# A change to a kernel

A Trainium2 kernel in raw Bass. Each change is traced through the code before it is run; then its result is given, and at the end why.

## The inputs

From the reference program:

~~~python
D_MODEL = 1024
BATCH = 1
SEQ = 512
DEPTH = 2
GRID_W = 64
Q_BLOCK = 128
RET_CHUNK = 128
NORM_EPS = 1e-6
DIFF_HEADS = 4
DIFF_HEAD_DIM = 64
DIFF_V_DIM = 2 * DIFF_HEAD_DIM
DIFF_WIDTH = DIFF_HEADS * DIFF_V_DIM
PARTIAL_ROT_DIM = DIFF_HEAD_DIM // 4
PARTIAL_ROPE_THETA = 500000.0
RET_HEADS = 4
RET_KEY_DIM = 128
RET_VAL_DIM = 128
RET_WIDTH = RET_HEADS * RET_VAL_DIM
RET_ROPE_THETA = 10000.0
GQA_Q_HEADS = 8
GQA_KV_HEADS = 2
GQA_GROUP = GQA_Q_HEADS // GQA_KV_HEADS
GQA_HEAD_DIM = 64
GQA_WIDTH = GQA_Q_HEADS * GQA_HEAD_DIM
AXIAL_DIM = GQA_HEAD_DIM // 2
AXIAL_ROPE_THETA = 10000.0
N_BRANCHES = 3
BRANCH_WIDTH = 512
D_FF = 4 * D_MODEL
IN_COLS = 7424
CTX_LEN = 256
D_MIX = D_MODEL
F_GROUPS = 4
F_GROUP_DIM = 64
F_WIDTH = F_GROUPS * F_GROUP_DIM
MLA_HEADS = 8
QK_NOPE_DIM = 64
QK_ROPE_DIM = 32
V_HEAD_DIM = 64
MLA_WIDTH = MLA_HEADS * V_HEAD_DIM
Q_LORA_RANK = 256
KV_LORA_RANK = 128
CONV_WIDTH = D_MIX - F_WIDTH - MLA_WIDTH
CONV_KERNEL = 31
N_MOD = 6
EPS = 1e-6
def setup_inputs(seed=0):
    out = dict(first_inputs(seed))
    for name, value in second_inputs(seed + 1).items():
        if name != "x":
            out[name + "_2"] = value
    return out
def setup_inputs(seed=0):
    import zlib
    import numpy as np
    out = dict(_drawn_inputs(seed))
    spreads = {}
    factors = {'diff_q_norm': 5.298,
     'diff_k_norm': 5.998,
     'diff_subln': 5.267,
     'ret_group_norm': 7.385,
     'gqa_q_norm': 8.0,
     'gqa_k_norm': 8.0,
     'ctx_2': 8.0,
     'c_ctx_2': 3.646,
     'b_mod_2': 5.203,
     'norm1_g_2': 8.0,
     'q_norm_g_2': 8.0,
     'w_uq_2': 3.764,
     'kv_norm_g_2': 8.0,
     'b_dw_2': 33.455,
     'conv_ln_g_2': 8.0,
     'conv_ln_b_2': 39.998,
     'norm2_g_2': 3.433}
    for name, (base, spread) in spreads.items():
        noise = np.random.default_rng([zlib.crc32(name.encode()), seed]).standard_normal(out[name].shape)
        drawn = base * np.exp(spread * noise) if base else spread * noise
        out[name] = __import__('jax').numpy.asarray(drawn.astype(out[name].dtype))
    for name, factor in factors.items():
        out[name] = (out[name] * factor).astype(out[name].dtype)
    return out
~~~

## The kernel

This version passes the check below. Parts that the changes do not touch are left out, as marked.

~~~python
import math
from contextlib import ExitStack
import numpy as np
import concourse.bass as bass
from concourse import mybir
F32 = mybir.dt.float32
F32R = mybir.dt.float32r
ACT = mybir.ActivationFunctionType
ALU = mybir.AluOpType
AX = mybir.AxisListType
P = 128
SEQ = 512
CTX = 256
ALL = SEQ + CTX
D = 1024
KT = D // P
# ... lines 17 to 26 left out
QUARTERS = 4
RAW = 4
HI_AHEAD, LO_AHEAD = 3, 2
PARTS = 4
# ... lines 31 to 41 left out
MOD_COLS = 6 * KT
# ... lines 43 to 48 left out
class Step:
    def __init__(self, name, width=0, aux=None, branch=None, chunk=None, column=None, columns=None, d=None, dst=None,
                 gain=None, gate_reuse=None, h=None, hd=None, head=None, index=None, jt=None, kind=None, last=None,
                 layer=None, maps=None, n=None, norm=None, pair=None, part=None, qt=None, root=None, rope=None,
                 scale=None, score=None, slot=None, sq=None, t=None, table=None, tap=None, tile=None, tiles=None,
                 use=None, v=None, what=None):
        self.name, self.width = name, width
        self.aux, self.branch, self.chunk, self.column, self.columns, self.d = aux, branch, chunk, column, columns, d
        self.dst, self.gain, self.gate_reuse, self.h, self.hd, self.head = dst, gain, gate_reuse, h, hd, head
        self.index, self.jt, self.kind, self.last, self.layer, self.maps = index, jt, kind, last, layer, maps
        self.n, self.norm, self.pair, self.part, self.qt, self.root = n, norm, pair, part, qt, root
        self.rope, self.scale, self.score, self.slot, self.sq, self.t = rope, scale, score, slot, sq, t
# ... lines 61 to 63 left out
MOD_GROUP = 3
BRANCH_TILES = {"diff": (0, 1, 2, 3), "ret": (11, 8, 9, 10), "gqa": (4, 5, 6, 7)}
BRANCH_KINDS = "diff", "ret", "gqa"
RET_UNITS, RET_SCORES = (25, 30), (119.5, 134)
def head_schedule(layer, num):
    events, ends = [], []
    def put(at, name, **more):
        s = Step(name, **more)
# ... lines 72 to 84 stand in the diff
        at = end + 0.5
        if r.gain is not None:
            at = end + 1.5
            put(at, "head_norm", rope=r)
            put(at + 0.4, "head_root", rope=r)
            put(at + 0.9, "head_scale", rope=r)
            at += 2
        put(at, "rotate", rope=r)
        put(at + 0.4, "roped", rope=r)
    def value(end, kind, hd=None):
        s = put(end + 1.5, "value_turn", kind=kind, hd=hd)
        put(end + 1.9, "value_turned", head=s)
    def finish(at, att, kind, h):
        if kind == "ret":
            mean = put(at + 2, "ret_mean", head=att)
            put(at + 2.3, "ret_centred", head=mean)
            put(at + 2.6, "ret_square", head=att).mean = mean
        final = put(at + 3.6, "final", head=att)
        put(at + 4, "final_root", head=final)
# ... lines 104 to 133 left out
    for n, (kind, part) in enumerate(order):
# ... lines 135 to 151 left out
        at = UNIT_START + UNIT_SPACE * unit + 1.05
        starts.append([at, at + 0.3, at + UNIT_SPACE, at + UNIT_SPACE + 0.3])
    for at in RET_SCORES:
        starts.append([at + 1.4 * t for t in range(4)])
    for h, places in enumerate(starts):
        at = places[0]
        made = put(at - 3, "decay", h=h, layer=layer, hd=rets[h])
# ... lines 159 to 165 left out
    at = ends[-1]
# ... lines 167 to 177 left out
            s.head.chunk, s.head.tile = num["chunk"](), num["tile"]()
# ... lines 179 to 264 left out
            s.chunk, s.tile = num["chunk"](), num["tile"]()
# ... lines 266 to 281 left out
    width = SEQ if last else ALL
# ... lines 283 to 285 left out
    def chunk(use, column, slot=0):
# ... lines 287 to 357 left out
        elif s.name in ("fourier_map", "conv_map"):
# ... lines 359 to 415 left out
        last = {"value_turn": -1, "swish_tile": -1, "final": -1}
        self.layers = []
        for layer in range(DEPTH):
# ... lines 419 to 429 left out
        self.first_chunks, self.first_tiles = num["chunk"].n, self.context_tile
        mark, self.second = {}, []
        for layer in range(DEPTH):
# ... lines 433 to 444 left out
        for parts, after in ((self.layers, None), (self.second, self.final)):
# ... lines 446 to 448 left out
        self.chunks = num["chunk"].n
# ... lines 450 to 453 left out
                    chunk=n["chunk"].n, tile=n["tile"].n, norm=n["norm"]())
# ... lines 455 to 466 left out
        for at, ang in blocks:
# ... lines 468 to 490 left out
    for half in range(2):
# ... lines 492 to 502 left out
def build(nc, a, out):
    plan = Plan()
    ctx = ExitStack()
    with ctx:
# ... lines 507 to 510 left out
        whi = sb("whi", [P, RAW, 1024], F32R)
# ... lines 512 to 514 left out
        wlo = sb("wlo", [P, RAW, 1024], F32R)
# ... lines 516 to 527 left out
        uhi = sb("uhi", [P, KT, SEQ], F32R, one_scope)
        ulo = sb("ulo", [P, KT, SEQ], F32R, one_scope)
# ... lines 530 to 538 left out
        mhi, mlo = bhi[:, 0:KT], blo[:, 0:KT]
# ... lines 540 to 581 left out
        mod_raw = sb("mod_raw", [P, MOD_GROUP, KT, P], scope=merge_scope)
# ... lines 583 to 597 left out
        yhi = sb("yhi", [P, KT, ALL], F32R)
        ylo = sb("ylo", [P, KT, ALL], F32R)
# ... lines 600 to 613 left out
        u2hi = sb("u2hi", [P, KT, ALL], F32R)
        u2lo = sb("u2lo", [P, KT, ALL], F32R)
# ... lines 616 to 636 left out
        ps = ctx.enter_context(nc.psum_tensor("ps", [P, 8, 512], F32))
        AUX, SCORE, TURN, ATT = 2, 4, 6, 7
        TURNED, OUT = 4, 6
        raw_in = [sem(f"raw_in{r}") for r in range(RAW)]
        w_hi, w_split, chunk_done = sem("w_hi"), sem("w_split"), sem("chunk_done")
# ... lines 642 to 646 left out
        bank_evac = [sem(f"bank_evac{b}") for b in range(2)]
# ... lines 648 to 655 left out
        v_ready, hi_ready, lo_ready = sem("v_ready"), sem("hi_ready"), sem("lo_ready")
# ... lines 657 to 660 left out
        m_hi, m_lo, act_passed, dve_linked = sem("m_hi"), sem("m_lo"), sem("act_passed"), sem("dve_linked")
# ... lines 662 to 664 left out
        mod_in = [sem(f"mod_in{b}") for b in range(MOD_GROUP)]
        mod_made, mod_kept, mod_turned = sem("mod_made"), sem("mod_kept"), sem("mod_turned")
# ... lines 667 to 678 left out
        def bank_wait(eng, sems, n):
            if n >= 2:
                eng.wait_ge(sems[n % 2], n // 2)
# ... lines 682 to 686 left out
        def ring(n):
            return ps[:, 2 * (n % 2):2 * (n % 2) + 2, :].rearrange("p b c -> p (b c)")
        mid = ps[:, 4:6, :].rearrange("p b c -> p (b c)")
        def pieces(width, first=0):
            return [(lo, min(lo + 512, width)) for lo in range(first, width, 512)]
        @block.sync
        def _(sp):
            sp.dma_start(xrow[:, :, :], a["x"][0].rearrange("(t p) d -> p t d", p=P)).then_inc(x_in, 16)
            def rows(name, view, at=0, width=P):
                n = view.shape[0]
                sp.dma_start(prow[ROW[name]:ROW[name] + n, at:at + width], view).then_inc(param_in, 16)
# ... lines 698 to 705 left out
            for name in ("diff_q_norm", "diff_k_norm", "gqa_q_norm", "gqa_k_norm"):
                for half in range(2):
                    n += rows(name, a[name], 64 * half, 64)
# ... lines 709 to 711 left out
            for l in range(DEPTH):
                for i, name in enumerate(("ret_decay_fwd", "ret_decay_bwd")):
                    at = (2 * l + i) * RET_HEADS
                    sp.dma_start(drow[0:1, at:at + RET_HEADS], a[name][l:l + 1]).then_inc(param_in, 16)
                    n += 1
            assert n == PARAM_DMAS
            def slot(chunk):
                if chunk >= RAW:
                    sp.wait_ge(chunk_done, chunk - RAW + 1)
                return chunk % RAW
            def column_chunk(chunk, w, column):
                r = slot(chunk)
                sp.dma_start(wraw[:, r, :].rearrange("p (k c) -> p k c", c=P),
                             w[:, column:column + P].rearrange("(k p) c -> p k c", p=P)).then_inc(raw_in[r], 16)
            def mlp_chunks(first, w_in, w_out, w_mod=None):
                w1 = w_in.rearrange("(k p) c -> p k c", p=P)
                with sp.Fori(0, QUARTERS) as q:
                    for half in range(2):
                        with sp.Fori(0, KT // RAW) as i:
                            for n in range(RAW):
                                j = RAW * i + n
                                at = first + KT * half + n
                                r = at % RAW
                                sp.wait_ge(chunk_done, 2 * KT * q + RAW * i + (at - RAW + 1))
                                if half == 0:
                                    src = w1[:, :, bass.ds(P * KT * q + P * j, P)]
                                else:
                                    src = w_out[bass.ds(D * q, D), bass.ds(P * j, P)].rearrange("(k p) c -> p k c", p=P)
                                sp.dma_start(wraw[:, r, :].rearrange("p (k c) -> p k c", c=P), src)\
                                  .then_inc(raw_in[r], 16)
                                if w_mod is not None and n:
                                    c = P * MOD_GROUP * (2 * KT // RAW * q + i) + P * (MOD_GROUP * KT // RAW * half + n - 1)
                                    sp.dma_start(mod_raw[:, n - 1], w_mod[:, :, bass.ds(c, P)])\
                                      .then_inc(mod_in[n - 1], 16)
            halves = 0
            for s in plan.layers:
                l = s.layer
                def half_chunk(chunk, dst, first, second):
                    nonlocal halves
                    r = slot(chunk)
                    view = dst(wraw[:, r, :])
                    sp.dma_start(view[0], first).then_inc(half_in, 16)
                    halves += 1
                    sp.wait_ge(half_in, 16 * halves)
                    sp.dma_start(view[1], second).then_inc(raw_in[r], 16)
                for step in s.heads:
                    if step.name == "part" and step.index == 0:
                        whole = step.head
                        if whole.kind == "pair":
                            w, at = a["w_in"][l].rearrange("(k p) c -> p k c", p=P), whole.columns
                            half_chunk(whole.chunk, lambda x: [
                                x.rearrange("p (k two c) -> p k two c", two=2, c=64)[:, :, i] for i in range(2)],
                                w[:, :, at:at + 64], w[:, :, at + 256:at + 320])
                        else:
                            column_chunk(whole.chunk, a["w_in"][l], whole.columns)
                    elif step.name == "branch":
# ... lines 768 to 770 left out
                            half_chunk(step.chunk, lambda x: [
                                x[64 * g:64 * (g + 1)].rearrange("p (k c) -> p k c", c=2 * P) for g in range(2)], w[0], w[1])
                        else:
                            r = slot(step.chunk)
                            sp.dma_start(wraw[:, r, :].rearrange("p (k c) -> p k c", c=2 * P),
                                         w.rearrange("(k p) c -> p k c", p=P)).then_inc(raw_in[r], 16)
                    elif step.name == "gate":
                        column_chunk(step.chunk, a["w_in"][l], GATES + D * step.n + P * step.d)
                for j in range(KT):
                    column_chunk(s.out.chunk + j, a["w_out"][l], P * j)
                mlp_chunks(s.mlp.chunk, a["w_mlp_in"][l], a["w_mlp_out"][l],
                           a["w_mod_2"][l].rearrange("(k p) c -> p k c", p=P))
            first_in = [step for step in plan.second[0].mixer if step.name == "in"][:HI_AHEAD]
            for step in first_in:
                column_chunk(step.chunk, a["w_in_2"][0], step.column)
            sp.wait_ge(chunk_done, plan.first_chunks)
            for b in range(2):
                bank_done(sp, bank_evac, plan.first_tiles - 2 + b)
            sp.dma_start(crow[:, :, :], a["ctx_2"][0].rearrange("(t p) d -> p t d", p=P)).then_inc(second_in, 16)
            sp.dma_start(prow2[0:2 * MOD_COLS, 0, :], a["b_mod_2"].rearrange("l (k p) -> (l k) p", p=P))\
                .then_inc(second_in, 16)
            sp.dma_start(prow2[0:DEPTH * TAPS * 2, 1, :], a["w_dw_2"].rearrange("l t (k p) -> (l t k) p", p=P))\
                .then_inc(second_in, 16)
            sp.dma_start(mats2[:, :, :], a["mats2"].rearrange("m p c -> p m c")).then_inc(second_in, 16)
            sp.dma_start(dft_features[:, :], a["dft_features"]).then_inc(second_in, 16)
            sp.dma_start(mla_ropes[:, :, :], a["mla_ropes"].rearrange("m p c -> p m c")).then_inc(second_in, 16)
            for s in plan.second:
                l = s.layer
                if l:
                    before = plan.second[l - 1]
                    sp.wait_ge(chunk_done, before.out.chunk + 1)
                sp.dma_start(wuq[:, :, :], a["w_uq_2"][l].rearrange("(k p) c -> p k c", p=P)).then_inc(static_in, 16)
                sp.dma_start(wukv[:, :, :], a["w_ukv_2"][l].rearrange("p (h c) -> p h c", c=P)).then_inc(static_in, 16)
                sp.dma_start(wfour[:, :, :], a["w_fourier_2"][l].rearrange("(k p) c -> p k c", p=P))\
                    .then_inc(static_in, 16)
                sp.dma_start(wpw[:, :, :], a["w_pw2_2"][l].rearrange("(k p) c -> p k c", p=P)).then_inc(static_in, 16)
# ... lines 807 to 813 left out
                sp.wait_ge(chunk_done, last_in + 1)
                for i in range(2):
                    sp.dma_start(dft[:, i], a["dft_positions"][i].rearrange("(k p) c -> p k c", p=P)).then_inc(dft_in, 16)
# ... lines 817 to 819 left out
            sp.wait_ge(y_ready, KT)
            sp.dma_start(out[0].rearrange("(t p) d -> p t d", p=P), yrow[:, :, :]).then_inc(out_done, 16)
            sp.wait_ge(out_done, 16)
        @block.gpsimd
        def _(pool):
# ... lines 825 to 830 left out
            pool.wait_ge(chunk_done, plan.first_chunks)
            for b in range(2):
                bank_done(pool, bank_evac, plan.first_tiles - 2 + b)
            pool.wait_ge(mod_turned, 2 * KT // RAW * QUARTERS * DEPTH)
# ... lines 835 to 838 left out
        def _(pe):
            def chunk_product(bank, slot, width, tile, x_hi, x_lo, ks, part=None, split=None, ready=None):
                whs = whi[:, slot].rearrange("p (k c) -> p k c", c=width)[:, :, tile * P:(tile + 1) * P]
                wls = wlo[:, slot].rearrange("p (k c) -> p k c", c=width)[:, :, tile * P:(tile + 1) * P]
                n = len(ks)
                for i, k in enumerate(ks):
                    if part is not None and i not in part:
                        continue
                    if split is not None:
                        pe.wait_ge(lo_ready, split + k + 1)
                    if ready is not None and k in ready:
                        pe.wait_ge(*ready[k])
                    pe.matmul(bank, whs[:, i], x_hi[:, k], start=(i == 0), stop=False)
# ... lines 852 to 857 stand in the diff
                if k >= 2:
                    pe.wait_ge(h_in, k - 1)
                for t in range(4):
                    last = pe.transpose(ps[:, k % 2, P * t:P * (t + 1)], xrow[:, t, P * k:P * (k + 1)], ident[:, :])
                last.then_inc(x_turned, 1)
            pe.wait_ge(param_in, 16 * PARAM_DMAS)
            pe.transpose(ps[:, TURN, 0:P], prow[:, :], ident[:, :]).then_inc(par_turned, 1)
# ... lines 865 to 869 left out
            def norm(n):
                pe.wait_ge(sq_used, n.sq + n.tiles)
                bank_wait(pe, aux_free, n.aux)
                pe.matmul(ps[:, AUX + n.aux % 2], mats[:, 4, :], root[:, n.root % 2], start=True, stop=True)\
                    .then_inc(norm_summed, 1)
            def mod_product(b, group):
                pe.wait_ge(mod_in[b], 16 * group + 16)
                pe.wait_ge(mod_kept, MOD_GROUP * group + (b + 1))
                for half in range(2):
                    for lane in range(4):
                        k = 4 * half + lane
                        last = pe.matmul(ps[32 * lane:32 * (lane + 1), SCORE + b, 0:P], silu_parts[:, k, :],
                                         mod_raw[:, b, k], start=(half == 0), stop=(half == 1))
                last.then_inc(mod_made, 1)
            def mod_turn(group):
                pe.wait_ge(mod_kept, MOD_GROUP * group + 2 * MOD_GROUP)
                for c in range(MOD_GROUP):
                    last = pe.transpose(ps[:, ATT, P * c:P * (c + 1)], mod_rows[:, P * c:P * (c + 1)], ident[:, :])
                last.then_inc(mod_turned, 1)
            pe.wait_ge(silu_ready, 1)
            for s in plan.layers:
                norm(s.norm1)
                for step in s.heads:
                    if step.name in ("part", "project"):
                        whole, i = (step.head, step.index) if step.name == "part" else (step, PARTS - 1)
                        if i == 0:
                            pe.wait_ge(w_split, whole.chunk + 1)
                            bank_wait(pe, bank_evac, whole.tile)
                        last = chunk_product(ps[:, whole.tile % 2], whole.chunk % RAW, P, 0, uhi, ulo, range(KT),
                                             range(KT * i // PARTS, KT * (i + 1) // PARTS),
                                             s.norm1.v if whole.chunk == s.norm1.chunk else None)
                        if step.name == "project":
                            last.then_inc(chunk_done, 1)
                    elif step.name == "head_norm":
                        r = step.rope
                        pe.wait_ge(sq_ready, r.sq + 1)
                        bank_wait(pe, aux_free, r.sum_aux)
                        pe.matmul(ps[:, AUX + r.sum_aux % 2], mats[:, 3, :], sq[:, r.sq % 2], start=True, stop=True)\
                            .then_inc(sq_used, 1)
                    elif step.name == "rotate":
# ... lines 910 to 914 left out
                        bank_wait(pe, aux_free, r.rot_aux)
# ... lines 916 to 925 left out
                    elif step.name == "score":
                        pe.wait_ge(rope_done, step.ropes_done)
                        q, k = (gq[:, step.h], gk) if step.kind == "gqa" else (qb[:, step.hd % 2], kb[:, step.hd % 2])
                        for m in range(2):
                            bank_wait(pe, score_free, step.unit + m)
# ... lines 931 to 934 left out
                    elif step.name == "ret_score":
                        if step.jt == 0:
                            pe.wait_ge(rope_done, step.ropes_done)
                        bank_wait(pe, score_free, step.unit)
# ... lines 939 to 965 left out
                    elif step.name == "ret_mean":
                        pe.wait_ge(att_free, step.head.att + 1)
                        bank_wait(pe, aux_free, step.aux)
                        pe.matmul(ps[:, AUX + step.aux % 2], mats[:, 4, :], fo[:, :], start=True, stop=True)\
                            .then_inc(mean_done, 1)
                    elif step.name == "final":
                        pe.wait_ge(fsq_ready, step.head.final_sq + 1)
                        bank_wait(pe, aux_free, step.aux)
                        pe.matmul(ps[:, AUX + step.aux % 2], mats[:, 4, :], fsq[:, :], start=True, stop=True)\
                            .then_inc(fsq_used, 1)
                    elif step.name == "branch":
                        pe.wait_ge(w_split, step.chunk + 1)
                        pe.wait_ge(att_free if step.n == 2 else lo_ready, step.ready)
                        for t in range(2):
                            bank_wait(pe, aux_free, step.aux + t)
                            last = chunk_product(ps[:, AUX + (step.aux + t) % 2], step.chunk % RAW, 2 * P, t, bhi, blo,
                                                 BRANCH_TILES[BRANCH_KINDS[step.n]])
                        last.then_inc(chunk_done, 1)
                    elif step.name == "gate":
                        pe.wait_ge(w_split, step.chunk + 1)
                        bank_wait(pe, bank_evac, step.tile)
                        chunk_product(ps[:, step.tile % 2], step.chunk % RAW, P, 0, uhi, ulo, range(KT))\
                            .then_inc(chunk_done, 1)
                with pe.Fori(0, KT // RAW) as i:
                    for b in range(RAW):
                        chunk, tile = s.out.chunk + b, s.out.tile + b
                        pe.wait_ge(w_split, RAW * i + (chunk + 1))
                        pe.wait_ge(bank_evac[tile % 2], RAW // 2 * i + tile // 2)
# ... lines 994 to 1022 stand in the diff
                        pe.matmul(out[:, lo:hi], whs[:, k], x_hi[:, k, lo:hi], start=(k == 0), stop=False)
                    for lo, hi in pieces(width):
                        pe.matmul(out[:, lo:hi], whs[:, k], x_lo[:, k, lo:hi], start=False, stop=False)
                    for lo, hi in pieces(width):
                        last = pe.matmul(out[:, lo:hi], wls[:, k], x_hi[:, k, lo:hi], start=False, stop=(k == KT - 1))
                return last
            for b in range(2):
                bank_done(pe, bank_evac, plan.first_tiles - 2 + b)
            pe.wait_ge(second_in, 16 * SECOND_DMAS)
            for i in range(2):
                bank_wait(pe, bank_evac, plan.context_tile + i)
# ... lines 1034 to 1042 left out
            def wide_norm(n):
                pe.wait_ge(sq_used, n.sq + n.tiles)
                pe.wait_ge(mid_evac, n.aux)
                for lo, hi in pieces(n.width):
                    last = pe.matmul(mid[:, lo:hi], mats2[:, 0, :], root2[:, lo:hi], start=True, stop=True)
                last.then_inc(norm_summed, 1)
            for s in plan.second:
                wide_norm(s.norm1)
                pe.wait_ge(static_in, 64 * (s.layer + 1))
# ... lines 1052 to 1062 stand in the diff
                        bank_wait(pe, bank_evac, step.tile)
                        pe.matmul(ring(step.tile)[0:QK, 0:SEQ], mats2[0:QK, 1, 0:QK], vst2[0:QK, 1, 0:SEQ], start=True,
                                  stop=True).then_inc(ring_done, 1)
                    elif name == "rank_norm":
                        bank_wait(pe, bank_evac, step.tile)
                        for j in range(step.tiles):
                            pe.wait_ge(sq_ready, step.sq + j + 1)
                            for lo, hi in pieces(step.width):
# ... lines 1071 to 1073 left out
                    elif name == "fourier_features":
                        for t in range(2):
                            bank_done(pe, bank_evac, s.marks["fourier", t])
                        bank_wait(pe, bank_evac, step.tile)
# ... lines 1078 to 1084 left out
                    elif name == "fourier_positions":
                        pe.wait_ge(dft_in, 32 * (s.layer + 1))
                        for i in range(2 if s.last else 3):
                            bank_done(pe, bank_evac, s.marks["fourier_features", i])
                        bank_wait(pe, bank_evac, step.tile)
# ... lines 1090 to 1102 left out
                    elif name == "fourier_map":
                        for t in range(2):
                            bank_done(pe, bank_evac, s.marks["fourier_positions", t])
                        bank_wait(pe, bank_evac, step.tile)
# ... lines 1107 to 1112 left out
                    elif name == "values":
                        pe.wait_ge(rank_normed, s.marks["normed", "kv"])
                        bank_wait(pe, bank_evac, step.tile)
# ... lines 1116 to 1120 left out
                    elif name == "head_query":
                        pe.wait_ge(rank_normed, s.marks["normed", "q"])
                        bank_wait(pe, bank_evac, step.tile)
# ... lines 1124 to 1128 left out
                    elif name == "head_key":
                        bank_wait(pe, bank_evac, step.tile)
# ... lines 1131 to 1134 left out
                    elif name == "head_rotate":
                        bank_done(pe, bank_evac, step.source)
                        bank_wait(pe, bank_evac, step.tile)
                        pe.matmul(ring(step.tile)[0:QK, 0:SEQ], mats2[0:QK, 1, 0:QK], sq2[0:QK, 0, 0:SEQ], start=True,
                                  stop=True).then_inc(ring_done, 1)
                    elif name == "mla_peak":
                        if step.qt == 0:
                            pe.wait_ge(mla_rope, step.rope + 1)
                            pe.wait_ge(key_rope, s.layer + 1)
                            bank_done(pe, bank_evac, step.key_tile)
                        bank_wait(pe, bank_evac, step.tile)
# ... lines 1146 to 1156 left out
                    elif name == "mla_row":
                        pe.wait_ge(mla_column, step.log + 1)
                        bank_wait(pe, bank_evac, step.tile)
# ... lines 1160 to 1177 left out
                    elif name == "mla_attend":
                        k = step.index
                        if k == 0:
                            pe.wait_ge(mla_att_free, step.outs)
# ... lines 1182 to 1193 left out
                    elif name == "conv_mean":
                        pe.wait_ge(conv_summed, 2 * (step.conv + 1))
                        bank_wait(pe, bank_evac, step.tile)
# ... lines 1197 to 1202 left out
                    elif name == "conv_norm":
                        pe.wait_ge(conv_sq, step.conv + 1)
                        bank_wait(pe, bank_evac, step.tile)
# ... lines 1206 to 1210 left out
                    elif name == "conv_map":
                        pe.wait_ge(conv_out, s.layer + 1)
                        bank_wait(pe, bank_evac, step.tile)
                        for lo, hi in pieces(step.width):
# ... lines 1215 to 1218 left out
                made = {5: (mla_att_free, s.mixed_outs)}
                for t in range(2):
                    n = s.marks["conv_map", t]
                    made[6 + t] = (bank_evac[n % 2], n // 2 + 1)
                with pe.Fori(0, KT // RAW) as i:
                    for b in range(RAW):
                        chunk, tile = s.out.chunk + b, s.out.tile + b
                        pe.wait_ge(w_split, RAW * i + (chunk + 1))
                        pe.wait_ge(bank_evac[tile % 2], RAW // 2 * i + tile // 2)
# ... lines 1228 to 1245 stand in the diff
                n = plan.final_tile + j
                if j < 2:
                    bank_wait(pe, bank_evac, n)
                else:
                    pe.wait_ge(y_ready, j - 1)
                for t in range(4):
                    last = pe.transpose(ring(n)[:, P * t:P * (t + 1)], vst2[:, (plan.final.v + j) % 2, P * t:P * (t + 1)],
# ... lines 1253 to 1255 left out
        def _(act):
# ... lines 1257 to 1274 left out
            def weight_hi(chunk, turn=0):
                r = chunk % RAW
                act.wait_ge(raw_in[r], 16 * turn + (16 * (chunk // RAW) + 16))
                act.activation(whi[:, r], wraw[:, r], ACT.Copy).then_inc(w_hi, 1)
# ... lines 1279 to 1299 left out
            def squares(n, first, chunk, dst, src):
                def tile_square(i, b):
                    tile, slot = first + b, (n.sq + b) % 2
                    act.wait_ge(bank_evac[tile % 2], RAW // 2 * i + (tile // 2 + 1))
                    act.wait_ge(sq_used, RAW * i + (n.sq + b - 1))
                    act.sem_inc(act_passed, 1)
# ... lines 1306 to 1309 left out
                whole = KT // RAW - (chunk + KT + HI_AHEAD > plan.chunks)
# ... lines 1311 to 1318 left out
            def norm(n):
                act.wait_ge(norm_summed, n.norm + 1)
                root_of(n.root, n.aux, D, NORM_EPS, (v_ready, n.v + n.tiles))
                if n.chunk:
                    act.wait_ge(chunk_done, n.chunk)
                for j in range(n.tiles):
                    act.wait_ge(v_ready, n.v + j + 1)
                    act.activation(uhi[:, j], vst[:, (n.v + j) % 2], ACT.Copy).then_inc(hi_ready, 1)
# ... lines 1327 to 1330 left out
            for s in plan.layers:
                norm(s.norm1)
                for step in s.heads:
                    if step.name == "project":
                        act.wait_ge(chunk_done, step.chunk + 1)
# ... lines 1336 to 1389 left out
                    elif step.name == "attended":
# ... lines 1391 to 1394 left out
                        else:
# ... lines 1396 to 1399 left out
                            if step.earlier_split >= 0:
                                act.wait_ge(lo_ready, step.earlier_split + 1)
# ... lines 1402 to 1417 left out
                    elif step.name == "gate":
                        act.wait_ge(chunk_done, step.chunk + 1)
# ... lines 1420 to 1429 left out
                def up(q):
                    act.wait_ge(chunk_done, 2 * KT * q + s.mlp.chunk)
                    act.sem_inc(act_passed, 1)
                    with act.Fori(0, KT // RAW) as i:
                        for b in range(RAW):
                            tile = KT * q + RAW * i + (s.mlp.tile_m + b)
                            act.wait_ge(chunk_done, 2 * KT * q + RAW * i + (s.mlp.chunk + b + 1))
                            act.wait_ge(m_lo, tile + 1)
# ... lines 1438 to 1442 left out
                            act.sem_inc(act_passed, 1)
# ... lines 1444 to 1479 left out
            def wide_norm(n, shift=None):
                act.wait_ge(norm_summed, n.norm + 1)
                wide_root(n.root, mid[:, 0:n.width], (mid_evac, n.aux + 1), D, NORM_EPS, (v_ready, n.v + n.tiles))
                act.wait_ge(chunk_done, n.chunk)
# ... lines 1484 to 1498 left out
            for s in plan.second:
                l = s.layer
                wide_norm(s.norm1, (l, 0))
                for step in s.mixer:
                    name, w = step.name, step.width
                    if name == "in":
                        act.wait_ge(chunk_done, step.chunk + 1)
# ... lines 1506 to 1541 left out
                    elif name in ("fourier_map", "conv_map"):
                        act.wait_ge(ring_done, step.ring + 1)
                        tile = step.index if name == "fourier_map" else 6 + step.t
                        act.activation(yhi[:, tile, 0:w], ring(step.tile)[:, 0:w], ACT.Copy).then_inc(y_hi, 1)
# ... lines 1546 to 1585 left out
                    elif name == "mla_out":
# ... lines 1587 to 1589 left out
                        act.activation(yhi[lo:lo + 64, 2 + step.h // 2, 0:w], src[:, 0:w], ACT.Copy).then_inc(y_hi, 1)
# ... lines 1591 to 1610 left out
                def wide_up(q):
                    act.wait_ge(chunk_done, 2 * KT * q + s.mlp.chunk)
                    act.sem_inc(act_passed, 1)
                    with act.Fori(0, KT // RAW) as i:
                        for b in range(RAW):
                            tile = KT * q + RAW * i + (s.mlp.tile_m + b)
                            m = vst2[:, b % 2:b % 2 + 1, 0:s.width]
                            act.wait_ge(chunk_done, 2 * KT * q + RAW * i + (s.mlp.chunk + b + 1))
                            act.wait_ge(m_lo, tile + 1)
# ... lines 1620 to 1624 left out
                            act.sem_inc(act_passed, 1)
                            act.activation(yhi[:, bass.ds(RAW * i + b, 1), 0:s.width], m, ACT.Copy).then_inc(m_hi, 1)
# ... lines 1627 to 1641 left out
        def _(dve):
            dve.sem_inc(m_lo, 2)
# ... lines 1644 to 1674 left out
            dve.sem_inc(mod_kept, MOD_GROUP)
            def weight_lo(chunk, turn=0):
                dve.wait_ge(w_hi, RAW * turn + (chunk + 1))
                r = chunk % RAW
                dve.tensor_tensor(wlo[:, r], wraw[:, r], whi[:, r].bitcast(F32), ALU.subtract).then_inc(w_split, 1)
# ... lines 1680 to 1686 left out
            def rest(n, dst, hi, v=None):
                dve.wait_ge(hi_ready, n + 1)
                dve.tensor_tensor(dst, vst[:, n % 2] if v is None else v, hi.bitcast(F32), ALU.subtract).then_inc(lo_ready, 1)
# ... lines 1690 to 1696 left out
            def sum_square(n, total, squared, i, b):
                slot = (n.sq + b) % 2
# ... lines 1699 to 1701 left out
                dve.tensor_tensor(total, total, squared[:, slot, 0:n.width], ALU.add).then_inc(sq_used, 1)
# ... lines 1703 to 1705 left out
            def norm(n, gain):
                inverse_root(n.root)
                for j in range(n.tiles):
                    buffer_wait(dve, lo_ready, n.v + j)
# ... lines 1710 to 1718 left out
            for s in plan.layers:
                l = s.layer
                norm(s.norm1, ROW["attn_norm"] + KT * l)
                for step in s.heads:
# ... lines 1723 to 1826 left out
                    elif step.name == "gate":
# ... lines 1828 to 1836 left out
                        elif step.index == 2:
                            buffer_wait(dve, lo_ready, step.v)
# ... lines 1839 to 1841 left out
                total = clear_sum(s.norm2, root)
                with dve.Fori(0, KT // RAW) as i:
                    for b in range(RAW):
                        weight_lo(s.out.chunk + b + LO_AHEAD, i)
                        dve.wait_ge(chunk_done, RAW * i + (s.out.chunk + b + 1))
                        add_tile(s.out.tile + b, RAW * i + b)
                        sum_square(s.norm2, total, sq, i, b)
                norm(s.norm2, ROW["mlp_norm"] + KT * l)
                def mods(b, l, group):
                    made = 2 * KT // RAW * QUARTERS * l + group
                    if b < MOD_GROUP:
                        dve.wait_ge(mod_made, MOD_GROUP * made + (b + 1))
                        dve.tensor_copy(mod_rows[:, P * b:P * (b + 1)], ps[:, SCORE + b, 0:P]).then_inc(mod_kept, 1)
                    else:
                        dve.wait_ge(mod_turned, made + 1)
                        parts = ps[:, ATT, 0:MOD_GROUP * P].rearrange("p (c s x) -> p c x s", c=MOD_GROUP, x=32)
                        dve.tensor_reduce(mod[:, l, bass.ds(MOD_GROUP * group, MOD_GROUP), :], parts[:, :, 0:2, :],
                                          axis=AX.X, op=ALU.add)
                def quarter(q, n=None):
                    turn = 2 * KT // RAW * q
                    with dve.Fori(0, KT // RAW) as i:
                        for b in range(RAW):
                            weight_lo(s.mlp.chunk + b + LO_AHEAD, turn + i)
                            dve.wait_ge(m_hi, KT * q + RAW * i + (s.mlp.tile_m + b + 1))
                            dve.tensor_tensor(mlo[:, bass.ds(RAW * i + b, 1), :], mst[:, b % 2:b % 2 + 1],
                                              mhi[:, bass.ds(RAW * i + b, 1), :].bitcast(F32), ALU.subtract)\
                                .then_inc(m_lo, 1)
                            mods(b, l, turn + i)
                    total = clear_sum(n, root) if n else None
                    with dve.Fori(0, KT // RAW) as i:
                        for b in range(RAW):
                            weight_lo(s.mlp.chunk + KT + b + LO_AHEAD, turn + i)
                            dve.wait_ge(chunk_done, 2 * KT * q + RAW * i + (s.mlp.chunk + KT + b + 1))
                            add_tile(s.mlp.tile + b, RAW * i + b)
# ... lines 1876 to 1894 left out
            def wide_norm(n, l, which):
                r = wide_inverse_root(n.root, n.width)
                def rest(j):
# ... lines 1898 to 1902 left out
                    last.then_inc(lo_ready, 1)
                for j in range(n.tiles):
                    buffer_wait(dve, lo_ready, n.v + j)
# ... lines 1906 to 1925 left out
            for s in plan.second:
# ... lines 1927 to 2045 left out
                with dve.Fori(0, KT // RAW) as i:
                    for b in range(RAW):
                        weight_lo(s.out.chunk + b + LO_AHEAD, i)
                        dve.wait_ge(chunk_done, RAW * i + (s.out.chunk + b + 1))
# ... lines 2050 to 2052 left out
                def wide_up(q):
                    with dve.Fori(0, KT // RAW) as i:
                        for b in range(RAW):
                            weight_lo(s.mlp.chunk + b + LO_AHEAD, 2 * KT // RAW * q + i)
                            dve.wait_ge(m_hi, KT * q + RAW * i + (s.mlp.tile_m + b + 1))
                            dve.tensor_tensor(ylo[:, bass.ds(RAW * i + b, 1), 0:s.width],
                                              vst2[:, b % 2:b % 2 + 1, 0:s.width],
                                              yhi[:, bass.ds(RAW * i + b, 1), 0:s.width].bitcast(F32), ALU.subtract)\
                                .then_inc(m_lo, 1)
                def wide_down(q, i, b):
                    dve.wait_ge(chunk_done, 2 * KT * q + RAW * i + (s.mlp.chunk + KT + b + 1))
# ... lines 2064 to 2101 left out
~~~

## The check

Each version is built for the chip and then run in the instruction-level simulator with its race detector on. The run must end, and the outputs must be finite and agree with the reference within bounds. A version can fail by a data race, a semaphore race, a deadlock, NaN or inf, wrong values, a read of memory that it has not written, or a refusal by the build. The simulator fills memory that was never written with NaN and refuses most reads of bytes that still belong to an earlier tile.

## Change 1, to the kernel above

~~~diff
--- before.py
+++ after.py
@@ -72,13 +72,14 @@
         events.append((at, len(events), s))
         return s
     def project(use, columns, **more):
-        at = PARTS * len(ends)
+        n = len(ends)
+        at, apart = (n, 2) if n < 2 else (PARTS * n, 1)
         whole = Step("project", use=use, columns=columns, layer=layer, **more)
         for i in range(PARTS - 1):
-            put(at + i, "part", index=i, head=whole)
-        events.append((at + PARTS - 1, len(events), whole))
-        ends.append(at + PARTS)
-        return at + PARTS
+            put(at + apart * i, "part", index=i, head=whole)
+        events.append((at + apart * (PARTS - 1), len(events), whole))
+        ends.append(at + apart * (PARTS - 1) + 1)
+        return ends[-1]
     def rope(dst, slot, table, hd=None, gain=None):
         return Step("rope", dst=dst, slot=slot, table=table, hd=hd, gain=gain)
     def turn_about(end, r):
@@ -852,6 +853,19 @@
                     pe.matmul(bank, whs[:, i], x_lo[:, k], start=False, stop=False)
                     last = pe.matmul(bank, wls[:, i], x_hi[:, k], start=False, stop=(i == n - 1))
                 return last
+            def pair_product(outs, chunks, x_hi, x_lo, width, split):
+                parts = [[w[:, chunk % RAW].rearrange("p (k c) -> p k c", c=P) for w in (whi, wlo)] for chunk in chunks]
+                for k in range(KT):
+                    pe.wait_ge(lo_ready, split + k + 1)
+                    for out, (whs, wls) in zip(outs, parts):
+                        for lo, hi in pieces(width):
+                            pe.matmul(out[:, lo:hi], whs[:, k], x_hi[:, k, lo:hi], start=(k == 0), stop=False)
+                        for lo, hi in pieces(width):
+                            pe.matmul(out[:, lo:hi], whs[:, k], x_lo[:, k, lo:hi], start=False, stop=False)
+                        for lo, hi in pieces(width):
+                            last = pe.matmul(out[:, lo:hi], wls[:, k], x_hi[:, k, lo:hi], start=False, stop=(k == KT - 1))
+                        if k == KT - 1:
+                            last.then_inc(chunk_done, 1)
             pe.wait_ge(x_in, 16)
             pe.wait_ge(pool_const, 3)
             for k in range(KT):
@@ -994,29 +1008,44 @@
                         chunk_product(ps[:, tile % 2], chunk % RAW, P, 0, ghi, glo, range(KT),
                                       split=s.heads_split_end - KT if b == 0 else None).then_inc(chunk_done, 1)
                 norm(s.norm2)
-                with pe.Fori(0, QUARTERS) as q:
+                def up_or_down(q, half, i, b):
+                    chunk, tile = s.mlp.chunk + KT * half + b, s.mlp.tile + KT * half + b
+                    made = {k: (m_lo, KT * q + (s.mlp.tile_m + max(k, 5) + 3)) for k in (0, 6, 7)}
+                    x_hi, x_lo = (mhi, mlo) if half else (uhi, ulo)
+                    pe.wait_ge(w_split, 2 * KT * q + RAW * i + (chunk + 1))
+                    pe.wait_ge(bank_evac[tile % 2], KT * q + RAW // 2 * i + tile // 2)
+                    chunk_product(ps[:, tile % 2], chunk % RAW, P, 0, x_hi, x_lo, range(KT),
+                                  ready=made if half and b == 0 else None).then_inc(chunk_done, 1)
+                def mods(q, half, i, b):
+                    group = 2 * KT // RAW * q + i + (2 * KT // RAW * QUARTERS * s.layer + KT // RAW * half)
+                    if b < MOD_GROUP:
+                        mod_product(b, group)
+                    else:
+                        mod_turn(group)
+                pe.wait_ge(w_split, s.mlp.chunk + 2)
+                for b in range(2):
+                    pe.wait_ge(bank_evac[(s.mlp.tile + b) % 2], (s.mlp.tile + b) // 2)
+                pair_product([ps[:, (s.mlp.tile + b) % 2] for b in range(2)], [s.mlp.chunk, s.mlp.chunk + 1], uhi, ulo,
+                             SEQ, s.norm2.v)
+                mods(0, 0, 0, 0)
+                mods(0, 0, 0, 1)
+                for n in range(2, KT):
+                    up_or_down(0, 0, n // RAW, n % RAW)
+                    mods(0, 0, n // RAW, n % RAW)
+                with pe.Fori(0, KT // RAW) as i:
+                    for b in range(RAW):
+                        up_or_down(0, 1, i, b)
+                        mods(0, 1, i, b)
+                with pe.Fori(1, QUARTERS) as q:
                     for half in range(2):
-                        made = {k: (m_lo, KT * q + (s.mlp.tile_m + max(k, 5) + 3)) for k in (0, 6, 7)}
-                        x_hi, x_lo = (mhi, mlo) if half else (uhi, ulo)
                         with pe.Fori(0, KT // RAW) as i:
                             for b in range(RAW):
-                                chunk, tile = s.mlp.chunk + KT * half + b, s.mlp.tile + KT * half + b
-                                pe.wait_ge(w_split, 2 * KT * q + RAW * i + (chunk + 1))
-                                pe.wait_ge(bank_evac[tile % 2], KT * q + RAW // 2 * i + tile // 2)
-                                chunk_product(ps[:, tile % 2], chunk % RAW, P, 0, x_hi, x_lo, range(KT),
-                                              split=s.norm2.v if half == b == 0 else None,
-                                              ready=made if half and b == 0 else None).then_inc(chunk_done, 1)
-                                group = 2 * KT // RAW * q + i + (2 * KT // RAW * QUARTERS * s.layer + KT // RAW * half)
-                                if b < MOD_GROUP:
-                                    mod_product(b, group)
-                                else:
-                                    mod_turn(group)
-            def wide_chunk_product(out, slot, x_hi, x_lo, width, split=None, ready=None):
+                                up_or_down(q, half, i, b)
+                                mods(q, half, i, b)
+            def wide_chunk_product(out, slot, x_hi, x_lo, width, ready=None):
                 whs = whi[:, slot].rearrange("p (k c) -> p k c", c=P)
                 wls = wlo[:, slot].rearrange("p (k c) -> p k c", c=P)
                 for k in range(KT):
-                    if split is not None:
-                        pe.wait_ge(lo_ready, split + k + 1)
                     if ready is not None and k in ready:
                         pe.wait_ge(*ready[k])
                     for lo, hi in pieces(width):
@@ -1052,11 +1081,17 @@
                 pe.wait_ge(second_const, 2)
                 for step in s.mixer:
                     name = step.name
-                    if name == "in":
+                    if name == "in" and step.chunk == s.norm1.chunk:
+                        both = [step] + [other for other in s.mixer if other.name == "in" and other.chunk == step.chunk + 1]
+                        pe.wait_ge(w_split, both[1].chunk + 1)
+                        for one in both:
+                            bank_wait(pe, bank_evac, one.tile)
+                        pair_product([ring(one.tile) for one in both], [one.chunk for one in both], u2hi, u2lo, step.width,
+                                     s.norm1.v)
+                    elif name == "in" and step.chunk > s.norm1.chunk + 1:
                         pe.wait_ge(w_split, step.chunk + 1)
                         bank_wait(pe, bank_evac, step.tile)
-                        wide_chunk_product(ring(step.tile), step.chunk % RAW, u2hi, u2lo, step.width,
-                                           s.norm1.v if step.chunk == s.norm1.chunk else None)\
+                        wide_chunk_product(ring(step.tile), step.chunk % RAW, u2hi, u2lo, step.width)\
                             .then_inc(chunk_done, 1)
                     elif name == "key_rotate":
                         bank_done(pe, bank_evac, step.source)
@@ -1228,18 +1263,29 @@
                         wide_chunk_product(ring(tile), chunk % RAW, yhi, ylo, s.width,
                                            ready=None if b else made).then_inc(chunk_done, 1)
                 wide_norm(s.norm2)
-                with pe.Fori(0, QUARTERS) as q:
+                def wide_up_or_down(q, half, i, b):
+                    chunk, tile = s.mlp.chunk + KT * half + b, s.mlp.tile + KT * half + b
+                    made = {k: (m_lo, KT * q + (s.mlp.tile_m + max(k, 5) + 3)) for k in (0, 6, 7)}
+                    x_hi, x_lo = (yhi, ylo) if half else (u2hi, u2lo)
+                    pe.wait_ge(w_split, 2 * KT * q + RAW * i + (chunk + 1))
+                    pe.wait_ge(bank_evac[tile % 2], KT * q + RAW // 2 * i + tile // 2)
+                    wide_chunk_product(ring(tile), chunk % RAW, x_hi, x_lo, s.width,
+                                       made if half and b == 0 else None).then_inc(chunk_done, 1)
+                pe.wait_ge(w_split, s.mlp.chunk + 2)
+                for b in range(2):
+                    pe.wait_ge(bank_evac[(s.mlp.tile + b) % 2], (s.mlp.tile + b) // 2)
+                pair_product([ring(s.mlp.tile + b) for b in range(2)], [s.mlp.chunk, s.mlp.chunk + 1], u2hi, u2lo, s.width,
+                             s.norm2.v)
+                for n in range(2, KT):
+                    wide_up_or_down(0, 0, n // RAW, n % RAW)
+                with pe.Fori(0, KT // RAW) as i:
+                    for b in range(RAW):
+                        wide_up_or_down(0, 1, i, b)
+                with pe.Fori(1, QUARTERS) as q:
                     for half in range(2):
-                        made = {k: (m_lo, KT * q + (s.mlp.tile_m + max(k, 5) + 3)) for k in (0, 6, 7)}
-                        x_hi, x_lo = (yhi, ylo) if half else (u2hi, u2lo)
                         with pe.Fori(0, KT // RAW) as i:
                             for b in range(RAW):
-                                chunk, tile = s.mlp.chunk + KT * half + b, s.mlp.tile + KT * half + b
-                                pe.wait_ge(w_split, 2 * KT * q + RAW * i + (chunk + 1))
-                                pe.wait_ge(bank_evac[tile % 2], KT * q + RAW // 2 * i + tile // 2)
-                                wide_chunk_product(ring(tile), chunk % RAW, x_hi, x_lo, s.width,
-                                                   s.norm2.v if half == b == 0 else None,
-                                                   made if half and b == 0 else None).then_inc(chunk_done, 1)
+                                wide_up_or_down(q, half, i, b)
             wide_norm(plan.final)
             for j in range(KT):
                 pe.wait_ge(v_ready, plan.final.v + j + 1)
~~~

### Trace

1. Hunks in order.
   - `project`: the first two projections' parts go at 0,2,4,6 and 1,3,5,7. Touches event order, `ps` banks 0/1 and chunks c, c+1.
   - `pair_product`: new. Reads `whi`/`wlo` of two slots, writes two outputs, waits `lo_ready`, increments `chunk_done` once per output at k=7.
   - First-phase MLP: pair for chunks 0 and 1, then `mods` for b=0 and b=1, then n=2..7 unrolled, the down half, and `Fori(1, QUARTERS)`. Touches `mod_raw`, `mod_in`, `mod_kept`, `mod_made`, `w_split`, `bank_evac`.
   - `wide_chunk_product` loses `split`.
   - `in` of the second phase: the first two are paired into `ring` tiles, and the second is skipped later.
   - Second-phase MLP: paired and peeled likewise, without mods.

2. Schedule of the heads. For n=0, `at, apart = 0, 2` gives parts at 0,2,4, the project at 6 and end 7. For n=1 the times are 1,3,5,7, end 8. For n=2, `PARTS * n` is 8, ending at 12 as before. Does chunk c+1 read `ulo` before it is split? The split wait is only on `whole.chunk == s.norm1.chunk`, but c's part i precedes c+1's part i in the PE stream and has waited for the same k pair. The `pe.wait_ge(lo_ready, split + k + 1)` of the first closes it. The accumulation groups alternate between banks `tile % 2`. The Trainium skill's PSUM page says `first_mm` clears bits only in the bank written, so neither group wipes the other if the tiles are consecutive.

3. Rope steps. With gain, project 0 now has head_norm 8.5, root 8.9, scale 9.4, rotate 10.5; project 1 has 9.5, 9.9, 10.4, 11.5. Scale of 1 now precedes rotate of 0. The slots visible are two deep (`sq[:, r.sq % 2]`, `AUX + n % 2`); the buffer that scale writes and the numbering are left out. Open, with no printed fault.

4. Weights for the pairs. `w_split` must reach `s.mlp.chunk + 2`. DVE in the out loop runs `weight_lo(s.out.chunk + b + LO_AHEAD, i)`. Its last trip, i=1, b=3, splits out.chunk+9, which is mlp.chunk+1. That stands before `norm(s.norm2, ...)`, so no cycle forms. Can slot c be overwritten while the pair reads it? Chunk c+4 is loaded only after `chunk_done` >= c+1, whose increment hangs on c's last matmul. Slot c+1 needs c+2, likewise.

5. Banks of the pair. The two waits are `bank_evac[(tile)%2] >= tile//2` for tile and tile+1, meaning the last two out tiles are evacuated. DVE's `add_tile` in the out loop does that before the norm. Output 0's reader starts on bank 0 while output 1's k=7 matmuls write bank 1: separate banks. Pieces are (0,512), or (0,512),(512,768) in a two-bank ring; each starts once at k=0. Operands are SBUF F32R as in `chunk_product`.

6. The mods, in PE order. Before: chunk 0, `mod_product(0)`, chunk 1, `mod_product(1)`, chunk 2. Now: chunks 0 and 1 with both `chunk_done` increments, then `mod_product(0)`, `mod_product(1)`, then chunk 2. Who refills `mod_raw`, and on what wait? SP in `mlp_chunks` has `sp.wait_ge(chunk_done, 2 * KT * q + RAW * i + (at - RAW + 1))`, then `if w_mod is not None and n:` it issues `sp.dma_start(mod_raw[:, n - 1], ...)`. Let F be the MLP's first chunk.
   - q=0, half=0, i=0, n=1: wait F-2, fills slot 0 for group 0.
   - n=2: wait F-1, slot 1. n=3: wait F, slot 2.
   - i=1, n=0: wait F+1, no mod.
   - i=1, n=1: wait 4 + F + 1 - 3 = F+2, fills slot 0 for group 1.
   - i=1, n=2: wait F+3, slot 1. n=3: F+4, slot 2.

7. Does F+2 still prove that group 0's slot 0 has been read? The readers are `mod_raw[:, b, k]` in `mod_product(0, 0)`, eight matmuls. Formerly F+2 came from chunk 1, issued after those eight, and the skill's TensorE page says matmuls complete in program order, so F+2 covered them. Now F+2 comes from `last.then_inc(chunk_done, 1)` inside `pair_product`, and `mods(0, 0, 0, 0)` is issued afterwards. Nothing in SP waits on `mod_made` or `mod_kept` before the DMA. Its only waits are the `chunk_done` ones.

8. Could another wait order it by accident? SP's previous DMA (chunk F+4, n=0) waits F+1 only. Loads into wraw slot (F+5)%4 add nothing beyond F+2. `mod_product(0)` waits `mod_in[0] >= 16` and `mod_kept >= 3*group+1`, which hold the PE back but not the DMA. A write of `mod_raw[:, 0]` therefore stands unordered with the PE's reads of those bytes. On `mod_in[0]`, the second DMA's increments are also no longer ordered after the PE's wait for 16, so a semaphore complaint is possible beside it.

9. Remaining slots. Slot 1 for group 1 waits F+3, from chunk 2, issued after `mods(0,0,0,1)`: ordered. Slot 2 waits F+4, from chunk 3, after `mods(0,0,0,2)`: ordered. In the loops from n=2 on, each chunk is followed by its mod, as before. Only slot 0 at group 1 has lost its cover, once per layer. PSUM target `SCORE + b` and the `mod_kept` counts are unchanged; group numbers 0, 1, then 2+i for the down half match the old formula.

10. Peeled loops. `up_or_down(0, 0, n // RAW, n % RAW)` for n=2: chunk = F+2, wait F+3, slot (F+2)%4. For n=4: i=1, b=0, wait 4+F+1 and bank wait 2 + tile//2. Both equal the loop form. The old `split` waits fall away, covered by the pair's wait for all eight k.

11. Second phase. The pair of `in` steps uses `step.width` for both and needs their tiles to be consecutive; the mixer's order is left out. `step.chunk > s.norm1.chunk + 1` skips exactly the second. The wide MLP has no `w_mod`, so the fault of step 7 does not recur there.

12. Weighing. The head interleaving and the `in` pairing rest on unseen lines but show no fault. The `mod_raw` slot 0 overwrite comes from printed lines and first arises in layer 0's MLP: a DMA released at F+2 against matmuls issued after F+2. No deadlock precedes it in the printed code. The race detector should report this DMA write against the PE read of `mod_raw`, with the `mod_in[0]` semaphore as the lesser alternative.

Verdict before the run: it fails with a data race (chance of passing: 6 in 100).

### Result

The version failed with a data race.

~~~text
RaceCondition: Single-core race (core 0)
WRITE(mod_raw) without proper synchronization with prior op READ(mod_raw) which is PE instruction #2376, but this WRITE is only synchronized with PE instructions through #2375. The current op is SDMA packets on HWDGE queue of SP (qSPDynamicHW) engines 0,1,2,3,4,5,6,7,8,9,10,11,12,13,14,15 (#126 on engine 0).
Prior Instruction I-4027 :  PE Matmult wait:S[mod_kept]>=1 out=[dt.float32@ps_set+2048:[[4096, 32], [1, 128]]] in=[dt.float32@mod_raw_set:[[3072, 128], [1, 128]], dt.float32@silu_parts_set:[[256, 128], [1, 32]]] start_tensor_calc=True stop_tensor_calc=False tile_size=(128, 32) tile_position=(0, 0) 
Current Instruction I-299 :  SP DMACopy out=[dt.float32@mod_raw_set:[[3072, 128], [128, 8], [1, 128]], R64[SP_bcreg0_lo:SP_bcreg0_hi]] in=[dt.float32@in_w_mod_2_set:R[SP_tmp_297][[6144, 128], [786432, 8], [1, 128]], R64[SP_bcreg0_lo:SP_bcreg0_hi]] queue=qSPDynamicHW mode=Copy oob_is_err=True cce_op=AluOpType.bypass single_packet=False ant_dge_precooked=True  update:S[mod_in0]+=16
~~~

## Trying a fix

Steps 6 to 8 found it. PE #2376, I-4027 with mod_kept>=1, is mod_product(0, 0); SP's I-299, which updates mod_in0, is the group 1 refill, ordered only through #2375, the end of the pair. The product must stand before the pair's second chunk_done increment, as it did before the change.

~~~diff
--- before.py
+++ after.py
@@ -1026,7 +1026,7 @@
                 for b in range(2):
                     pe.wait_ge(bank_evac[(s.mlp.tile + b) % 2], (s.mlp.tile + b) // 2)
+                mods(0, 0, 0, 0)
                 pair_product([ps[:, (s.mlp.tile + b) % 2] for b in range(2)], [s.mlp.chunk, s.mlp.chunk + 1], uhi, ulo,
                              SEQ, s.norm2.v)
-                mods(0, 0, 0, 0)
                 mods(0, 0, 0, 1)
                 for n in range(2, KT):
~~~

The refill of slot 0 waits for F+2, which the pair now gives after mod_product(0), so both the reads and the wait on mod_in[0] precede it. That product needs only the first mod DMA, released at F-2, and earlier mod_kept counts, so no cycle forms. Its PSUM bank 4 is written earlier, but still after norm2's sums, which follow the heads. The second phase's pairing remains the main unseen risk. Chance of passing: 84 in 100.

The patched version passed the check.

The run confirms that the race on slot 0 is gone and that no second fault shows; the patched version was not run on a chip. The patch cures the fault and keeps the pairing. It adds one order: the first mod DMA of each layer must now land before the pair starts. The head interleaving and the second phase's hunks passed only together with the rest.

## Why change 1 failed

The rule is that a wait on a counter protects only reads that are ordered to finish before the increment that meets it. SP refills `mod_raw` on `chunk_done` alone. Before the change, chunk F+1 was issued after `mod_product(0, 0)`, and matmuls complete in program order, so F+2 covered the reads.

The rule comes from the code and the message. The Trainium skill's page "DMA: Bandwidth & Descriptors" says DMA engines wait on no semaphore themselves and that any wait happens on the issuing sequencer, so on a chip too nothing beyond SP's `chunk_done` wait holds this write back. Whether the data is corrupted there was not tried.

The trace in hindsight. The forecast was right. Steps 6 and 7 decided it, and both hold: the wait of F+2, and the reads issued after it. The `mod_in[0]` doubt of step 8 is not reported by the message. In the patched version PE waits on `mod_in[0]` before the pair, so the increments released at F+2 are ordered after that wait and the doubt falls too. Steps 3 and 11 rested on left-out lines (buffer numbering, mixer order), and step 5 leaned on `add_tile`, whose body is not printed. The patched version keeps all those places, so they are clean in the simulator only.

To carry over. When products are paired or hoisted so that a completion counter rises before work formerly issued between them, recompute every wait on that counter, including those on another queue that used it as cover for a different buffer, here `chunk_done` for `mod_raw`.
